# A change to a kernel

A Trainium2 kernel in Tile for eight cores. Each change is traced through the code before it is run; then its result is given, and at the end why.

## The inputs

From the reference program:

~~~python
D_MODEL = 1024
BATCH = 1
SEQ = 1024
DEPTH = 1
MIX_WIDTH = D_MODEL
SGU_WIDTH = MIX_WIDTH // 2
SGU_GROUPS = 8
SGU_GROUP_DIM = SGU_WIDTH // SGU_GROUPS
CHUNK = 128
DIFF_WIDTH = MIX_WIDTH - SGU_WIDTH
DIFF_HEADS = 4
DIFF_HEAD_DIM = DIFF_WIDTH // (2 * DIFF_HEADS)
DIFF_V_DIM = 2 * DIFF_HEAD_DIM
Q_BLOCK = 128
REL_BUCKETS = 32
REL_MAX_DIST = 128
PEER_HEADS = 8
PEER_N_KEYS = 128
PEER_EXPERTS = PEER_N_KEYS * PEER_N_KEYS
PEER_TOPK = 16
PEER_KEY_DIM = 256
PEER_HALF = PEER_KEY_DIM // 2
PEER_TOKEN_BLOCK = 128
IN_COLS = 2 * SGU_WIDTH + 3 * DIFF_WIDTH
N_ADA = 6
EPS = 1e-6
kernel_name = "hybrid_sgu_diffattn_peer_block"
_drawn_inputs = setup_float32
def setup_float32(seed: int = 0) -> dict:
    key = jax.random.key(0)
    ks = jax.random.split(key, 20)
    f32 = jnp.float32
    D = D_MODEL
    nrm = lambda k, shape, s: jax.random.normal(k, shape, f32) * s
    return {
        "x": nrm(ks[0], (BATCH, SEQ, D), 1.0),
        "c": nrm(ks[1], (BATCH, D), 1.0),
        "w_ada": nrm(ks[2], (DEPTH, D, N_ADA * D), 0.5 * D ** -0.5),
        "b_ada": nrm(ks[3], (DEPTH, N_ADA * D), 0.01),
        "norm_g": 1.0 + nrm(ks[4], (DEPTH, 4, D), 0.05),
        "w_in": nrm(ks[5], (DEPTH, D, IN_COLS), D ** -0.5),
        "sgu_ln_g": 1.0 + nrm(ks[6], (DEPTH, SGU_WIDTH), 0.05),
        "sgu_ln_b": nrm(ks[7], (DEPTH, SGU_WIDTH), 0.01),
        "sgu_w": nrm(ks[8], (DEPTH, SGU_GROUPS, CHUNK, CHUNK), CHUNK ** -0.5),
        "sgu_b": 1.0 + nrm(ks[9], (DEPTH, SGU_GROUPS, CHUNK), 0.1),
        "diff_lambda": nrm(ks[10], (DEPTH, 4, DIFF_HEAD_DIM), 0.1),
        "diff_subln_g": 1.0 + nrm(ks[11], (DEPTH, DIFF_V_DIM), 0.05),
        "rel_bias": nrm(ks[12], (REL_BUCKETS, DIFF_HEADS), 0.5),
        "w_out": nrm(ks[13], (DEPTH, MIX_WIDTH, D), MIX_WIDTH ** -0.5),
        "peer_w_query": nrm(ks[14], (DEPTH, D, PEER_HEADS * PEER_KEY_DIM), D ** -0.5),
        "peer_sub_keys": nrm(ks[15], (DEPTH, PEER_HEADS, 2, PEER_N_KEYS, PEER_HALF), PEER_HALF ** -0.5),
        "peer_u": nrm(ks[16], (DEPTH, PEER_EXPERTS, D), D ** -0.5),
        "peer_v": nrm(ks[17], (DEPTH, PEER_EXPERTS, D), D ** -0.5),
    }
def setup_float32(seed=0):
    import zlib
    import numpy as np
    out = dict(_drawn_inputs(seed))
    spreads = {}
    factors = {'sgu_ln_b': 5.417}
    for name, (base, spread) in spreads.items():
        noise = np.random.default_rng([zlib.crc32(name.encode()), seed]).standard_normal(out[name].shape)
        drawn = base * np.exp(spread * noise) if base else spread * noise
        out[name] = __import__('jax').numpy.asarray(drawn.astype(out[name].dtype))
    for name, factor in factors.items():
        out[name] = (out[name] * factor).astype(out[name].dtype)
    return out
def setup_inputs():
    return {k: jnp.asarray(v).astype(jnp.bfloat16) for k, v in setup_float32(0).items()}
~~~

## The kernel

This version passes the check below.

~~~python
import math
import numpy as np
import concourse.bass as bass
from concourse import mybir
F32 = mybir.dt.float32
F16 = mybir.dt.float16
BF16 = mybir.dt.bfloat16
U16 = mybir.dt.uint16
I32 = mybir.dt.int32
ALU = mybir.AluOpType
ACT = mybir.ActivationFunctionType
AX = mybir.AxisListType
ALL = ("core_a", "core_b", "hbm")
GROUPS = [list(range(8))]
EPS = 1e-6
MASKED = -60000.0
def input_shard_spec():
    return {
        "x": (None, ALL, None),
        "peer_u": (None, ALL, None),
        "peer_w_query": (None, None, ALL),
        "peer_sub_keys": (None, ALL, None, None, None),
        "peer_v": (None, ALL, None),
    }
def _bucket_onehot():
    n = np.maximum(np.arange(-1023, 1024), 0)
    nf = np.maximum(n, 1).astype(np.float32)
    large = 16 + (np.log(nf / np.float32(16)) / np.float32(math.log(8.0)) * np.float32(16)).astype(np.int32)
    b = np.where(n < 16, n, np.minimum(large, 31))
    e = np.zeros((33, 2048), np.float16)
    for i in range(2047):
        d = 1023 - i
        if d >= 0:
            e[b[d + 1023], i] = 1.0
        else:
            e[32, i] = 1.0
    return e
def kernel(tc, ins, outs):
    with tc.manual_schedule():
        _body(tc, ins, outs)
def _body(tc, ins, outs):
    nc = tc.nc
    V, S, P, PE, SY = nc.vector, nc.scalar, nc.gpsimd, nc.tensor, nc.sync
    pid = SY.partition_id()
    x_d = ins["x"][0]
    wada_d = ins["w_ada"][0]
    win_d = ins["w_in"][0]
    wout_d = ins["w_out"][0]
    wq_d = ins["peer_w_query"][0]
    sk_d = ins["peer_sub_keys"][0]
    u_d = ins["peer_u"][0]
    v_d = ins["peer_v"][0]
    out_d = outs[0][0]
    eye = np.eye(128, dtype=np.float16)
    c_eye = nc.inline_tensor(eye, name="c_eye")
    c_anti = nc.inline_tensor(np.ascontiguousarray(eye[::-1]), name="c_anti")
    c_bkt = nc.inline_tensor(_bucket_onehot(), name="c_bkt")
    c_tri = nc.inline_tensor(np.triu(np.ones((128, 128), np.float16)), name="c_tri")
    c_ind = nc.inline_tensor(np.kron(np.eye(8), np.ones((1, 64))).astype(np.float16), name="c_ind")
    msk = (np.arange(128)[:, None] // 32 == np.arange(16)[None, :] % 8 // 2).astype(np.float32)
    c_msk = nc.inline_tensor(msk, name="c_msk")
    lr_d = nc.dram_tensor("lr_scratch", [4, 1152], F16)
    gr_d = nc.dram_tensor("gr_scratch", [16, 128], F16)
    pool = tc.alloc_tile_pool(name="main", bufs=1)
    placed = []
    reserved = {}
    def T(shape, dt, name, a=0, b=99):
        size = 2 if dt in (F16, BF16, U16) else 4
        for n in shape[1:]:
            size *= n
        off = place(name, (size + 63) // 64 * 64, a, b)
        return pool.tile(shape, dt, name=name, tag=name, offset=off)
    def place(name, size, a, b):
        if name in reserved:
            return reserved[name]
        off = 0
        for o, e in sorted((o, o + z) for o, z, f, l in placed if f <= b and a <= l):
            if off + size <= o:
                break
            off = max(off, e)
        assert off + size <= 207 * 1024, (name, off, size)
        placed.append((off, size, a, b))
        return off
    K = 1024
    for n, z, f, l in (
        ("UT", 32 * K, 1, 9), ("wq", 4 * K, 3, 6), ("vsb", 32 * K, 7, 11), ("act", 32 * K, 6, 11), ("win", 24 * K, 0, 3), ("wing", 16 * K, 1, 3),
        ("grecv0", 8 * K, 8, 11), ("grecv1", 8 * K, 8, 11), ("grecv2", 8 * K, 8, 11), ("grecv3", 8 * K, 8, 11),
        ("h2all0", 8 * K, 5, 9), ("h2all1", 8 * K, 5, 9), ("gsend0", 8 * K, 8, 8), ("gsend1", 8 * K, 8, 8),
        ("oa0", 4 * K, 8, 8), ("oa1", 4 * K, 8, 8), ("ob0", 4 * K, 8, 8), ("ob1", 4 * K, 8, 8),
        ("grow", 4 * K, 0, 99), ("x1", 4 * K, 0, 99), ("junk", 2 * K, 0, 99), ("iot", 4 * K, 5, 8),
        ("wout", 16 * K, 0, 4), ("kall", 8 * K, 1, 3), ("vall", 8 * K, 1, 3),
    ):
        reserved[n] = place(n, z, f, l)
    ps = tc.alloc_tile_pool(name="ps", bufs=4, space=bass.MemoryType.PSUM)
    ps2 = tc.alloc_tile_pool(name="ps2", bufs=2, space=bass.MemoryType.PSUM)
    def bank(dt=F32, shape=(128, 512)):
        return ps.tile(list(shape), dt, name="bank", tag="bank")
    def bank2():
        return ps2.tile([128, 1024], F32, name="bank2", tag="bank2")
    warm = T([128, 8], F32, "warm", 0, 0)
    P.memset(warm[:], 0.0)
    smA = T([64, 128], BF16, "smA", 0, 0)
    P.memset(smA[:], 0.0)
    smB = T([64, 128], BF16, "smB", 0, 0)
    P.memset(smB[:], 0.0)
    rbx = T([33, 4], BF16, "rbx", 0, 2)
    P.memset(rbx[:], MASKED)
    mhalf = T([128, 8], F32, "mhalf")
    P.memset(mhalf[:], -0.5)
    ident = T([128, 128], F16, "ident")
    S.dma_start(out=ident[:], in_=c_eye[:])
    bada_v = ins["b_ada"][0].rearrange("(a b) -> a b", b=128)
    wada_v = wada_d.rearrange("(k p) n -> p k n", p=128)
    win_v = win_d.rearrange("(k p) n -> p k n", p=128)
    S.dma_start(out=smA[0:8, :], in_=ins["c"][0].rearrange("(a b) -> a b", b=128))
    wadaA = T([128, 8, 256], BF16, "wadaA", 0, 0)
    SY.dma_start(out=wadaA[:], in_=wada_v[:, :, bass.ds(pid * 256, 256)])
    SY.dma_start(out=smA[8:10, :], in_=bada_v[bass.ds(pid * 2, 2), :])
    xb = T([128, 1024], BF16, "xb", 0, 6)
    S.dma_start(out=xb[:], in_=x_d)
    S.dma_start(out=rbx[0:32, :], in_=ins["rel_bias"][:, :])
    ewin = T([33, 1152], F16, "ewin", 0, 2)
    SY.dma_start(out=ewin[:], in_=c_bkt[:, bass.ds((7 - pid) * 128, 1152)])
    P.dma_start(out=smB[8:40, :], in_=ins["norm_g"][0].rearrange("n (a b) -> (n a) b", b=128))
    P.dma_start(out=smB[46:47, :], in_=ins["diff_subln_g"][0:1, :])
    SY.dma_start(out=smB[42:46, :], in_=bada_v[bass.ds(pid * 4 + 16, 4), :])
    win = T([128, 8, 1536], BF16, "win", 0, 3)
    SY.dma_start(out=win[:, :, 512:768], in_=win_v[:, :, 1536:1792])
    lamb = T([128, 256], BF16, "lamb", 0, 2)
    P.dma_start(out=lamb[:], in_=ins["diff_lambda"].rearrange("o a b -> o (a b)").broadcast_to([128, 256]))
    anti = T([128, 128], F16, "anti", 0, 3)
    P.dma_start(out=anti[:], in_=c_anti[:])
    sgub = T([8, 128], BF16, "sgub", 0, 3)
    P.dma_start(out=sgub[:], in_=ins["sgu_b"][0])
    ind8 = T([8, 512], F16, "ind8", 0, 3)
    P.dma_start(out=ind8[:], in_=c_ind[:])
    S.activation(warm[:], warm[:], ACT.Tanh)
    identb = T([128, 128], BF16, "identb")
    V.tensor_copy(identb[:], ident[:])
    junk = T([128, 1024], BF16, "junk")
    st = T([128, 16], F32, "st")
    xbp = [T([128, 512], BF16, f"xbp{i}", 1, 5) for i in range(2)]
    def rstd_of(out, ms, w=1):
        P.tensor_scalar(out, ms, EPS, None, ALU.add)
        P.tensor_tensor(out, out, mhalf[:, 0:w], ALU.pow)
    tp = bank(BF16, (128, 1024))
    PE.transpose(tp[:, 0:64], smA[:], identb[0:64, 0:64])
    smt = T([128, 64], F32, "smt")
    cT = T([128, 16], F32, "cT", 0, 0)
    V.tensor_copy(cT[:], tp[:, 0:16])
    th = T([128, 8], F32, "th", 0, 0)
    S.activation(th[:], tp[:, 0:8], ACT.Tanh, scale=0.5)
    V.tensor_scalar(cT[:, 0:8], cT[:, 0:8], 0.5, None, ALU.mult)
    scT = T([128, 8], F16, "scT", 0, 4)
    V.scalar_tensor_tensor(scT[:], th[:], 1.0, cT[:, 0:8], ALU.add, ALU.mult)
    S.activation(junk[:], xb[:], ACT.Square, scale=1.0 / 32, accum_out=st[:, 0:1])
    rbh = T([33, 4], F16, "rbh", 2, 2)
    V.tensor_copy(rbh[:], rbx[:])
    def modulation(wa, n, name, bias, mark):
        mps = bank()
        for j in range(n):
            for k in range(8):
                PE.matmul(mps[:, j:j + 1], wa[:, k, j * 128:(j + 1) * 128], scT[:, k:k + 1], start=(k == 0), stop=(k == 7))
        mine = T([128, n], F32, name + "_mine", 0, 4)
        V.tensor_tensor(mine[:], mps[:, 0:n], bias, ALU.add)
        V.tensor_copy(mark, mine[0:1, 0:2])
        return mine
    def warmup(n):
        wb = bank()
        for _ in range(n):
            PE.matmul(wb[:], identb[:], xb[:, 0:512], start=True, stop=True)
    mineA = modulation(wadaA, 2, "modA", cT[:, 8:10], win[0:1, 0, 768:770])
    SY.dma_start(out=win[:, :, 768:1024], in_=win_v[:, :, 1792:2048])
    everyA = T([128, 8, 2], F32, "modA")
    with tc.collective(replica_groups=GROUPS, shared_outs=[everyA[:]], sems=1) as cc:
        inc = cc.remote_dma_broadcast_einops(everyA[:], mineA[:], remote_sem=cc.sems[0], repeat="R p f -> S p R f")
        cc.wait_inc(cc.sems[0], inc, acquire=[everyA[:]])
    modA = everyA[:].rearrange("p r f -> p (r f)")
    lrs = T([4, 1152], F16, "lrs", 2, 2)
    lb = [bank(), bank(), bank()]
    for j in range(3):
        PE.matmul(lb[j][0:4, 0:384], rbh[:], ewin[:, j * 384:j * 384 + 384], start=True, stop=True)
    V.tensor_copy(lrs[:, 0:384], lb[0][0:4, 0:384])
    S.copy(lrs[:, 384:768], lb[1][0:4, 0:384])
    S.copy(lrs[:, 768:1152], lb[2][0:4, 0:384])
    S.dma_start(out=lr_d[:, :], in_=lrs[:])
    S.dma_start(out=win[:, :, 0:512], in_=win_v[:, :, 1024:1536])
    tpb = bank(BF16, (128, 1024))
    PE.transpose(tpb[:, 0:64], smB[:], identb[0:64, 0:64])
    V.tensor_copy(smt[:], tpb[:, 0:64])
    ngT = smt[:, 8:40]
    rstd_of(st[:, 1:2], st[:, 0:1])
    dgx = T([128, 128], F16, "dgx", 0, 5)
    V.tensor_scalar(dgx[:], ident[:], st[:, 1:2], None, ALU.mult)
    warmup(2)
    tpx = [bank(), bank()]
    for k in range(8):
        PE.matmul(tpx[k // 4][:, k % 4 * 128:k % 4 * 128 + 128], xb[:, k * 128:(k + 1) * 128], dgx[:], start=True, stop=True)
    hk = [T([128, 2, 1024], F16, f"hk{i}", 2, 3) for i in range(2)]
    hk_src = [bass.AP(lr_d, i * 2304, [[1, 128], [1152, 2], [1, 1024]]) for i in range(2)]
    SY.dma_start(out=hk[0][:], in_=hk_src[0])
    warmup(4)
    def scale_T(src, dst, a, b):
        for i in range(4):
            sl = slice(i * 128, i * 128 + 128)
            V.tensor_scalar(dst[0][:, i, :], src[0][:, sl], a[:, i:i + 1], b[:, i:i + 1], ALU.mult, ALU.add)
            S.activation(dst[1][:, i, :], src[1][:, sl], ACT.Identity, bias=b[:, 4 + i:5 + i], scale=a[:, 4 + i:5 + i])
    a1c = T([128, 8], F32, "a1c", 0, 1)
    V.scalar_tensor_tensor(a1c[:], modA[:, 8:16], 1.0, ngT[:, 0:8], ALU.add, ALU.mult)
    hT = [T([128, 4, 128], F16, f"hT{i}", 1, 3) for i in range(2)]
    scale_T(tpx, hT, a1c, modA[:, 0:8])
    qT = T([128, 2, 4, 128], F16, "qT", 1, 3)
    P.memset(qT[:], 0.0)
    kT = T([128, 512], F16, "kT", 1, 3)
    kb = bank()
    for h in range(4):
        for k in range(8):
            PE.matmul(kb[:, h * 128:(h + 1) * 128], win[:, k, 512 + h * 128:640 + h * 128], hT[k // 4][:, k % 4, :], start=(k == 0), stop=(k == 7))
    S.copy(kT[:], kb[:])
    S.copy(hk[1][0:1, 0, 0:4], kT[0:1, 0:4])
    SY.dma_start(out=hk[1][:], in_=hk_src[1])
    SY.dma_start(out=win[:, :, 1024:1536], in_=win_v[:, :, 2048:2560])
    wadaB = T([128, 8, 512], BF16, "wadaB", 1, 4)
    SY.dma_start(out=wadaB[:], in_=wada_v[:, :, bass.ds(pid * 512 + 2048, 512)])
    lsum = T([128, 4], F32, "lsum", 2, 2)
    ljunk = T([128, 128], F32, "ljunk", 2, 2)
    for i in range(2):
        V.tensor_tensor(ljunk[:, 0:64], lamb[:, i * 128:i * 128 + 64], lamb[:, i * 128 + 64:i * 128 + 128], ALU.mult)
        V.tensor_reduce(lsum[:, i:i + 1], ljunk[:, 0:64], AX.X, ALU.add)
    S.activation(lsum[:, 2:4], lsum[:, 0:2], ACT.Exp)
    nlam = T([128, 1], F32, "nlam")
    V.scalar_tensor_tensor(nlam[:], lsum[:, 3:4], -0.2, lsum[:, 2:3], ALU.add, ALU.subtract)
    subg = T([128, 1], F32, "subg", 0, 4)
    V.tensor_scalar(subg[:], smt[:, 46:47], 0.8, None, ALU.mult)
    kall = T([128, 8, 512], F16, "kall", 1, 3)
    vall = T([128, 8, 512], F16, "vall", 1, 3)
    modB = everyB = T([128, 8, 4], F32, "modB")
    modB = everyB[:].rearrange("p r f -> p (r f)")
    block = tc.collective(replica_groups=GROUPS, shared_outs=[kall[:], vall[:], everyB[:]], sems=3)
    cc = block.__enter__()
    def broadcast(i, dst, src):
        inc = cc.remote_dma_broadcast_einops(dst, src, remote_sem=cc.sems[i], repeat="R p f -> S p R f")
        return lambda: cc.wait_inc(cc.sems[i], inc, acquire=[dst])
    broadcast(0, kall[:], kT[:])()
    for i in range(2):
        P.tensor_copy(
            xbp[i][:].rearrange("p (b a l) -> p a b l", b=4, a=4),
            xb[:].rearrange("p (a b l r) -> p r a b l", a=4, b=4, l=32)[:, i])
    qb = bank()
    for h in range(4):
        for k in range(8):
            PE.matmul(qb[:, h * 128:(h + 1) * 128], win[:, k, h * 128:128 + h * 128], hT[k // 4][:, k % 4, :], start=(k == 0), stop=(k == 7))
    for c in range(2):
        hp = slice(c * 64, c * 64 + 64)
        V.tensor_scalar(qT[hp, c], qb[hp, :].rearrange("p (h t) -> p h t", h=4), 0.125, None, ALU.mult)
    warmup(12)
    sguw = T([128, 8, 128], BF16, "sguw", 1, 3)
    tri = T([128, 128], F16, "tri", 1, 3)
    lnb = T([128, 2, 512], BF16, "lnb", 1, 3)
    kmask = T([128, 16], F32, "kmask", 1, 4)
    SY.dma_start(out=sguw[:], in_=ins["sgu_w"][0].rearrange("g t s -> t g s"))
    SY.dma_start(out=tri[:], in_=c_tri[:])
    SY.dma_start(out=lnb[:, 0, :], in_=ins["sgu_ln_g"][0:1, :].broadcast_to([128, 512]))
    SY.dma_start(out=lnb[:, 1, :], in_=ins["sgu_ln_b"][0:1, :].broadcast_to([128, 512]))
    SY.dma_start(out=kmask[:], in_=c_msk[:])
    wout = T([128, 8, 1024], BF16, "wout", 0, 4)
    sk = T([128, 2, 128], BF16, "sk", 1, 6)
    uns = [T([128, 8, 256], BF16, f"un{i}", 3 if i < 4 else 5, 6) for i in range(8)]
    wq = T([128, 8, 256], BF16, "wq", 3, 6)
    UT = T([128, 16, 4, 128, 2], BF16, "UT", 1, 9)
    def load_u(g):
        for a in range(4):
            SY.dma_start(
                out=uns[g][a * 32:a * 32 + 32],
                in_=u_d[g * 256:(g + 1) * 256, a * 256:(a + 1) * 256].rearrange("(m l) d -> l m d", l=32))
    def load_wq():
        for a in range(4):
            SY.dma_start(
                out=wq[a * 32:a * 32 + 32].rearrange("l (b r) n -> l b r n", b=4),
                in_=wq_d[a * 256:(a + 1) * 256].rearrange("(b l r) n -> l b r n", b=4, l=32))
    def transpose_u(et):
        src = uns[et // 2][:, et % 2 * 4:et % 2 * 4 + 4, :].bitcast(I32).rearrange("p m (b l) -> p m b l", b=4)
        dst = UT[:, et].rearrange("p b e r -> p (b e r)").bitcast(I32).rearrange("p (b m l) -> p m b l", b=4, m=4)
        V.transpose(dst, src)
    wing = T([128, 8, 1024], BF16, "wing", 1, 3)
    def later_loads():
        SY.dma_start(out=wing[:, :, 0:512], in_=win_v[:, :, 0:512])
        SY.dma_start(out=wout[:], in_=wout_d.rearrange("(k p) n -> p k n", p=128))
        SY.dma_start(out=sk[:], in_=sk_d[0].rearrange("c n k -> n c k"))
        load_wq()
        for g in range(4):
            load_u(g)
    vg = T([128, 512], F32, "vg", 2, 3)
    ug = T([128, 512], F16, "ug", 2, 3)
    bs = T([128, 8], F32, "bs", 2, 3)
    vn = T([128, 512], F32, "vn", 2, 3)
    vln = T([128, 512], F16, "vln", 2, 3)
    wsT = T([128, 8, 128], F16, "wsT", 2, 3)
    ab = T([128, 1024], F16, "ab", 2, 4)
    abT = T([128, 8, 128], F16, "abT", 3, 4)
    zb = {}
    def sgu_in(i):
        zb[i] = bank2()
        c0 = (512, 0)[i]
        for k in range(8):
            PE.matmul(zb[i][:, 0:512], hT[k // 4][:, k % 4, :], wing[:, k, c0:c0 + 512], start=(k == 0), stop=(k == 7))
        S.activation((vg, ug)[i][:], zb[i][:, 0:512], ACT.Gelu_apprx_tanh)
    def sgu_norm():
        V.bn_stats(bs[:, 0:6], vg[:])
        V.bn_aggr(st[:, 2:4], bs[:, 0:6])
        rstd_of(st[:, 4:5], st[:, 3:4])
        V.scalar_tensor_tensor(vn[:], vg[:], st[:, 2:3], lnb[:, 0, :], ALU.subtract, ALU.mult)
    def sgu_norm2():
        V.scalar_tensor_tensor(vln[:], vn[:], st[:, 4:5], lnb[:, 1, :], ALU.mult, ALU.add)
    def sgu_w():
        tps = bank(BF16, (128, 1024))
        for g in range(8):
            PE.transpose(tps[:, g * 128:(g + 1) * 128], sguw[:, g, :], identb[:])
        V.tensor_tensor(wsT[:], tps[:].rearrange("p (g t) -> p g t", g=8), tri[:].unsqueeze(1).broadcast_to([128, 8, 128]), ALU.mult)
    def sgu_mix():
        mx = bank()
        PE.matmul(mx[:], sgub[:], ind8[:], start=True, stop=False)
        for g in range(8):
            PE.matmul(mx[:, g * 64:(g + 1) * 64], wsT[:, g, :], vln[:, g * 64:(g + 1) * 64], start=False, stop=(g == 7))
        V.tensor_tensor(ab[:, 0:512], mx[:], ug[:], ALU.mult)
    def sgu_T():
        tpg = bank(F16, (128, 1024))
        for k in range(4):
            PE.transpose(tpg[:, k * 128:(k + 1) * 128], ab[:, k * 128:(k + 1) * 128], ident[:])
        S.copy(abT[:, 0:4, :], tpg[:, 0:512].rearrange("p (k t) -> p k t", k=4))
    pp = [T([128, 1024], F16, f"pp{i}", 3, 3) for i in range(6)]
    dd = [T([128, 128], F16, f"dd{i}", 3, 3) for i in range(6)]
    aa = [T([128, 512], F16, f"aa{i}", 3, 3) for i in range(4)]
    nms = [T([128, 4], F32, f"nm{i}", 3, 3) for i in range(8)]
    so = T([128, 8], F32, "so", 3, 3)
    lbs = {}
    def logits(u):
        h, c = u // 2, u % 2
        lb2 = lbs[u] = bank2()
        for hf in range(2):
            sl = slice(hf * 512, hf * 512 + 512)
            PE.matmul(lb2[:, sl], anti[:], hk[h // 2][:, h % 2, sl], start=True, stop=False)
            PE.matmul(
                lb2[:, sl], qT[:, c, h, :], kall[:, hf * 4:hf * 4 + 4, h * 128:(h + 1) * 128],
                start=False, stop=True,
            )
        V.tensor_reduce(nms[u][:, 0:1], lb2[:], AX.X, ALU.max, negate=True)
        S.activation(pp[u % 6][:], lb2[:], ACT.Exp, bias=nms[u][:, 0:1], accum_out=nms[u][:, 1:2])
    def diag(u):
        nm, d = nms[u], dd[u % 6]
        V.reciprocal(nm[:, 2:3], nm[:, 1:2])
        if u % 2 == 0:
            V.tensor_scalar(d[:], ident[:], nm[:, 2:3], None, ALU.mult)
        else:
            V.tensor_scalar(d[:], ident[:], nm[:, 2:3], nlam[:, 0:1], ALU.mult, ALU.mult)
    obs_ = {}
    def combine(h, hf):
        at = bank()
        for b in range(4):
            j = hf * 4 + b
            for c in range(2):
                u = 2 * h + c
                PE.matmul(at[:, b * 128:(b + 1) * 128], pp[u % 6][:, j * 128:(j + 1) * 128], dd[u % 6][:], start=(c == 0), stop=(c == 1))
        ats = aa[(2 * h + hf) % 4]
        S.copy(ats[:], at[:])
    def pv(h):
        if h == 0:
            obs_[0] = bank()
        ob = obs_[0]
        for j in range(8):
            src = aa[(2 * h + j // 4) % 4]
            PE.matmul(
                ob[:, h * 128:(h + 1) * 128], src[:, (j % 4) * 128:(j % 4 + 1) * 128],
                vall[:, j, h * 128:(h + 1) * 128], start=(j == 0), stop=(j == 7),
            )
        S.activation(junk[:, h * 128:(h + 1) * 128], ob[:, h * 128:(h + 1) * 128], ACT.Square, scale=128.0 ** -0.5, accum_out=so[:, h:h + 1])
        rstd_of(so[:, 4 + h:5 + h], so[:, h:h + 1])
    def norm_head(h):
        V.tensor_scalar(ab[:, 512 + h * 128:640 + h * 128], obs_[0][:, h * 128:(h + 1) * 128], so[:, 4 + h:5 + h], None, ALU.mult)
    def head_T(lo, hi):
        tph = bank(F16, (128, 1024))
        for h in range(lo, hi):
            PE.transpose(tph[:, h * 128:(h + 1) * 128], ab[:, 512 + h * 128:640 + h * 128], ident[:])
        S.activation(
            abT[:, 4 + lo:4 + hi, :], tph[:, lo * 128:hi * 128].rearrange("p (h t) -> p h t", t=128), ACT.Copy, scale=subg[:, 0:1])
    skT = T([128, 2, 128], BF16, "skT", 1, 6)
    def keys_T():
        tpk = bank(BF16, (128, 1024))
        for c in range(2):
            PE.transpose(tpk[:, c * 128:(c + 1) * 128], sk[:, c, :], identb[:])
        V.tensor_copy(skT[:], tpk[:, 0:256].rearrange("p (c n) -> p c n", c=2))
    selr = T([128, 4, 128], F32, "selr", 2, 4)
    for q in range(4):
        P.tensor_copy(
            selr[:, q].rearrange("p (a l) -> p a l", a=4),
            ident[:, q // 2 * 64:q // 2 * 64 + 64].rearrange("p (l r) -> p r l", r=2)[:, q % 2].unsqueeze(1).broadcast_to([128, 4, 32]))
    ones16 = T([128, 128], F16, "ones16", 3, 6)
    P.memset(ones16[:], 1.0)
    grow = T([128, 2, 1024], F16, "grow")
    gd = [T([128, 8, 128], F16, "gd0", 3, 4), T([128, 8, 128], F16, "gd1", 5, 6)]
    def gate_rows(i):
        for hf in range(2):
            gp = bank()
            PE.matmul(gp[:], ones16[:], gd[i][:, hf * 4:hf * 4 + 4, :], start=True, stop=True)
            S.copy(grow[:, i, hf * 512:hf * 512 + 512], gp[:])
    def combine_pair(h):
        combine(h, 0)
        combine(h, 1)
    woutv = wout[:].rearrange("p k (m r) -> p r k m", r=2)
    def ymm(yb, ks, first, last):
        for k in ks:
            for n in range(2):
                PE.matmul(yb[n][:, 0:512], abT[:, k, :], woutv[:, n, k], start=(k == first), stop=(k == last))
    logits(0)
    logits(1)
    logits(2)
    diag(0)
    logits(3)
    diag(1)
    vv = T([128, 512], F16, "vv", 1, 3)
    vb = bank()
    for k in range(8):
        PE.matmul(vb[:], hT[k // 4][:, k % 4, :], win[:, k, 1024:1536], start=(k == 0), stop=(k == 7))
    V.tensor_copy(vv[:], vb[:])
    V.tensor_copy(wing[0:1, 0, 512:516], vv[0:1, 0:4])
    SY.dma_start(out=wing[:, :, 512:1024], in_=win_v[:, :, 512:1024])
    wait_v = broadcast(1, vall[:], vv[:])
    combine_pair(0)
    logits(4)
    diag(2)
    diag(3)
    mineB = modulation(wadaB, 4, "modB", smt[:, 42:46], wing[0:1, 0, 0:2])
    wait_modB = broadcast(2, everyB[:], mineB[:])
    later_loads()
    combine_pair(1)
    logits(5)
    diag(4)
    wait_v()
    pv(0)
    sgu_w()
    logits(6)
    diag(5)
    norm_head(0)
    combine_pair(2)
    logits(7)
    diag(6)
    pv(1)
    diag(7)
    norm_head(1)
    wait_modB()
    block.__exit__(None, None, None)
    asc = T([128, 2, 8], F32, "asc", 3, 6)
    V.scalar_tensor_tensor(asc[:, 0, :], modB[:, 16:24], 1.0, ngT[:, 16:24], ALU.add, ALU.mult)
    V.tensor_copy(asc[:, 1, :], modB[:, 8:16])
    gcol = T([128, 16], F16, "gcol", 3, 6)
    V.tensor_tensor(gcol[:, 0:8], modB[:, 0:8], ngT[:, 8:16], ALU.mult)
    V.tensor_tensor(gcol[:, 8:16], modB[:, 24:32], ngT[:, 24:32], ALU.mult)
    P.tensor_tensor(gd[0][:], ident[:].unsqueeze(1).broadcast_to([128, 8, 128]), gcol[:, 0:8].unsqueeze(2).broadcast_to([128, 8, 128]), ALU.mult)
    sgu_in(0)
    sgu_norm()
    combine_pair(3)
    pv(2)
    sgu_in(1)
    sgu_norm2()
    norm_head(2)
    pv(3)
    gate_rows(0)
    sgu_mix()
    head_T(0, 3)
    norm_head(3)
    sgu_T()
    pb = bank()
    for q in range(4):
        PE.matmul(
            pb[:, q * 16:q * 16 + 16], selr[:, q], asc[:].rearrange("p v k -> p (v k)"), start=True, stop=True)
    pmx = T([128, 4, 16], F32, "pmx", 3, 6)
    V.tensor_tensor(pmx[:], pb[:, 0:64].rearrange("p (q v) -> p q v", q=4), kmask[:].unsqueeze(1).broadcast_to([128, 4, 16]), ALU.mult)
    a2p = T([128, 2, 8], F32, "a2p", 3, 6)
    for v in range(2):
        V.tensor_reduce(
            a2p[:, v].rearrange("p (h u) -> p u h", h=2), pmx[:, :, v * 8:v * 8 + 8].rearrange("p u (a h) -> p u h a", h=2), AX.X, ALU.add)
    keys_T()
    head_T(3, 4)
    yb = [bank2(), bank2()]
    ymm(yb, (4, 5, 6, 0, 1, 2, 3, 7), 4, 7)
    yg = [T([128, 4, 4, 32], F32, f"yg{i}", 4, 6) for i in range(2)]
    x1 = T([128, 1024], F32, "x1")
    x1h = [T([128, 4, 128], F16, f"x1h{i}", 4, 5) for i in range(2)]
    abl = "p (a b l) -> p a b l"
    for i in range(2):
        S.activation(junk[:, i * 512:i * 512 + 512], yb[i][:, 0:512], ACT.Square, scale=1.0 / 32, accum_out=st[:, 5 + i:6 + i])
    for i in (1, 0):
        V.tensor_tensor(
            yg[i][:].rearrange("p b a l -> p a b l"), yb[i][:, 0:512].rearrange(abl, a=4, b=4),
            grow[:, 0].rearrange("p (m r) -> p r m", r=2)[:, i].rearrange(abl, a=4, b=4), ALU.mult)
    ygf = [t[:].rearrange("p b a l -> p (b a l)") for t in yg]
    P.tensor_scalar(st[:, 6:7], st[:, 5:6], st[:, 6:7], EPS, ALU.add, ALU.add)
    P.tensor_tensor(st[:, 6:7], st[:, 6:7], mhalf[:, 0:1], ALU.pow)
    for i in (1, 0):
        V.scalar_tensor_tensor(x1h[i][:].rearrange("p b m -> p (b m)"), ygf[i], st[:, 6:7], xbp[i][:], ALU.mult, ALU.add)
        S.activation(junk[:, i * 512:i * 512 + 512], x1h[i][:].rearrange("p b m -> p (b m)"), ACT.Square, scale=1.0 / 32, accum_out=st[:, 7 + i:8 + i])
    P.tensor_scalar(st[:, 9:10], st[:, 7:8], st[:, 8:9], EPS, ALU.add, ALU.add)
    P.tensor_tensor(st[:, 9:10], st[:, 9:10], mhalf[:, 0:1], ALU.pow)
    warmup(17)
    V.tensor_scalar(dgx[:], ident[:], st[:, 9:10], None, ALU.mult)
    tp2 = [bank(), bank()]
    for k in range(8):
        PE.matmul(tp2[k // 4][:, k % 4 * 128:k % 4 * 128 + 128], x1h[k % 2][:, k // 2, :], dgx[:], start=True, stop=True)
    h2T = [T([128, 4, 128], F16, f"h2T{i}", 5, 6) for i in range(2)]
    warmup(4)
    scale_T(tp2, h2T, a2p[:, 0], a2p[:, 1])
    for et in range(8):
        transpose_u(et)
    yn = T([128, 512, 2], F32, "yn", 5, 6)
    for i in range(2):
        S.activation(
            yn[:, :, i].rearrange(abl, a=4, b=4), yg[i][:].rearrange("p b a l -> p a b l"),
            ACT.Copy, scale=st[:, 6:7])
    h2all = [T([128, 8, 512], F16, f"h2all{i}", 5, 9) for i in range(2)]
    with tc.collective(replica_groups=GROUPS, shared_outs=[t[:] for t in h2all], sems=2) as cc:
        incs = [
            cc.remote_dma_broadcast_einops(h2all[i][:], h2T[i][:].rearrange("p k t -> p (k t)"), remote_sem=cc.sems[i], repeat="R p f -> S p R f")
            for i in range(2)
        ]
        for i in range(2):
            cc.wait_inc(cc.sems[i], incs[i], acquire=[h2all[i][:]])
    TC = 16
    iot = T([128, 128, TC], F16, "iot", 5, 8)
    P.iota(iot[:], [[1, 128], [0, TC]], base=0, channel_multiplier=0, allow_small_or_imprecise_dtypes=True)
    iot16 = T([128, 16, 128], F16, "iot16", 5, 7)
    P.iota(iot16[:], [[1, 16], [0, 128]], base=0, channel_multiplier=0, allow_small_or_imprecise_dtypes=True)
    P.tensor_tensor(x1[:], yn[:].rearrange("p m r -> p (m r)"), xb[:], ALU.add)
    P.tensor_copy(uns[4][0:1, 0, 0:8], h2T[0][0:1, 0, 0:8])
    for g in range(4, 8):
        load_u(g)
    P.tensor_tensor(gd[1][:], ident[:].unsqueeze(1).broadcast_to([128, 8, 128]), gcol[:, 8:16].unsqueeze(2).broadcast_to([128, 8, 128]), ALU.mult)
    for et in range(8, 16):
        transpose_u(et)
    qqT = [T([128, 1024], BF16, f"qqT{c}", 6, 6) for c in range(2)]
    sc = T([128, 16, 128], F32, "sc", 6, 7)
    qps = [bank2(), bank2()]
    for kh in range(2):
        for c in range(2):
            for hf in range(2):
                for k in range(kh * 4, kh * 4 + 4):
                    PE.matmul(
                        qps[c][:, hf * 512:hf * 512 + 512], wq[:, k, c * 128:(c + 1) * 128],
                        h2all[kh][:, hf * 4:hf * 4 + 4, k % 4 * 128:k % 4 * 128 + 128], start=(k == 0), stop=(k == 7))
    S.copy(qqT[0][:], qps[0][:])
    V.tensor_copy(qqT[1][:], qps[1][:])
    def score(q):
        sp = bank()
        for i in range(4):
            PE.matmul(sp[:, i * 128:(i + 1) * 128], qqT[i % 2][:, (q * 2 + i // 2) * 128:(q * 2 + i // 2 + 1) * 128], skT[:, i % 2, :], start=True, stop=True)
        S.copy(sc[:, q * 4:q * 4 + 4, :], sp[:].rearrange("p (i t) -> p i t", i=4))
    act = T([128, 16, 4, 8, 32], BF16, "act", 6, 11)
    def unit(n):
        hh, et = n // 16, n % 16
        ub_ = bank()
        for k in range(8):
            PE.matmul(
                ub_[:], UT[:, et, k // 2, :, k % 2],
                h2all[k // 4][:, :, k % 4 * 128 + hh * 64:k % 4 * 128 + hh * 64 + 64],
                start=(k == 0), stop=(k == 7),
            )
        S.activation(
            act[:, et, hh * 2:hh * 2 + 2].rearrange("p c r t -> p r c t"),
            ub_[:].rearrange("p (r c t) -> p r c t", r=8, c=2), ACT.Gelu_apprx_tanh,
        )
    def experts(lo, hi):
        for n in range(lo, hi):
            unit(n)
    unit(0)
    for q in range(4):
        score(q)
    gate_rows(1)
    vsb = T([128, 16, 1024], BF16, "vsb", 7, 11)
    SY.dma_start(out=vsb[:], in_=v_d.rearrange("(t p) d -> p t d", p=128))
    NEG = -3.0e38
    s16 = T([128, 16, 16], F32, "s16", 6, 7)
    i16 = T([128, 16, 16], U16, "i16", 6, 7)
    srs = [T([128, 128], F32, f"sr{i}", 6, 7) for i in range(4)]
    def top16(vals, idxs, srcs, work):
        n = range(len(srcs))
        for i in n:
            V.max(vals[i][:, 0:8], srcs[i])
        for i in n:
            V.max_index(idxs[i][:, 0:8], vals[i][:, 0:8], srcs[i])
        for i in n:
            V.match_replace(work[i], vals[i][:, 0:8], srcs[i], NEG)
        for i in n:
            V.max(vals[i][:, 8:16], work[i])
        for i in n:
            V.max_index(idxs[i][:, 8:16], vals[i][:, 8:16], work[i])
    for hc in range(0, 16, 2):
        two = (hc, hc + 1)
        top16([s16[:, i] for i in two], [i16[:, i] for i in two], [sc[:, i, :] for i in two], [srs[i % 4][:] for i in two])
    experts(1, 15)
    i16f = T([128, 16, 16], F16, "i16f", 7, 7)
    V.tensor_copy(i16f[:], i16[:])
    s16v = s16[:].rearrange("p (h c) k -> p h c k", c=2)
    cand = T([128, 8, 112], F32, "cand", 7, 7)
    cA = cand[:, :, 0:64].rearrange("p h (a b) -> p h a b", a=4)
    cB = cand[:, :, 64:112].rearrange("p h (a b) -> p h a b", b=4)
    V.tensor_tensor(cA, s16v[:, :, 0, 0:4].unsqueeze(3).broadcast_to([128, 8, 4, 16]), s16v[:, :, 1, :].unsqueeze(2).broadcast_to([128, 8, 4, 16]), ALU.add)
    V.tensor_tensor(cB, s16v[:, :, 0, 4:16].unsqueeze(3).broadcast_to([128, 8, 12, 4]), s16v[:, :, 1, 0:4].unsqueeze(2).broadcast_to([128, 8, 12, 4]), ALU.add)
    t16 = T([128, 8, 16], F32, "t16", 7, 7)
    pos = T([128, 8, 16], U16, "pos", 7, 7)
    crs = [T([128, 112], F32, f"cr{i}", 7, 7) for i in range(4)]
    for h in range(0, 8, 2):
        two = (h, h + 1)
        top16([t16[:, i] for i in two], [pos[:, i] for i in two], [cand[:, i, :] for i in two], [crs[i % 4][:] for i in two])
    ge = T([128, 8, 16], F32, "ge", 7, 7)
    V.tensor_tensor(ge[:], t16[:], t16[:, :, 0:1].broadcast_to([128, 8, 16]), ALU.subtract)
    S.activation(ge[:], ge[:], ACT.Exp)
    experts(15, 18)
    pu = pos[:].rearrange("p h k -> p (h k)")
    dec = {n: T([128, 128], U16, n, 7, 7) for n in ("a1", "a2", "s4", "s2")}
    dcf = {n: T([128, 128], F16, n, 7, 7) for n in ("lt", "m1", "m2", "n1", "n2", "ra", "rb")}
    a1, a2, s4, s2 = (dec[n][:] for n in ("a1", "a2", "s4", "s2"))
    lt, m1, m2, n1, n2, ra, rb = (dcf[n][:] for n in ("lt", "m1", "m2", "n1", "n2", "ra", "rb"))
    V.tensor_scalar(a1, pu, 15, None, ALU.bitwise_and)
    V.tensor_scalar(a2, pu, 3, None, ALU.bitwise_and)
    V.tensor_scalar(s4, pu, 4, None, ALU.logical_shift_right)
    V.tensor_scalar(s2, pu, 2, None, ALU.logical_shift_right)
    V.tensor_scalar(lt, pu, 64.0, None, ALU.is_lt)
    V.tensor_tensor(m1, s4, s2, ALU.subtract)
    V.tensor_tensor(n1, a1, a2, ALU.subtract)
    V.scalar_tensor_tensor(m2, m1, 12.0, lt, ALU.add, ALU.mult)
    V.tensor_tensor(n2, n1, lt, ALU.mult)
    V.scalar_tensor_tensor(ra, s2, -12.0, m2, ALU.add, ALU.add)
    V.tensor_tensor(rb, n2, a2, ALU.add)
    i16v = i16f[:].rearrange("p (h c) k -> p h c k", c=2)
    psend = T([128, 8, 3, 16], F16, "psend", 7, 7)
    eqs = [T([128, 16, 128], F16, f"eq{ci}", 7, 7) for ci in range(2)]
    for ci, src in ((0, ra), (1, rb)):
        V.tensor_tensor(eqs[ci][:], src.unsqueeze(1).broadcast_to([128, 16, 128]), iot16[:], ALU.is_equal)
    for ci, eng in ((0, P), (1, V)):
        e4 = eqs[ci][:].rearrange("p j (h k) -> p j h k", h=8)
        keys = i16v[:, :, ci, :].rearrange("p h j -> p j h").unsqueeze(3).broadcast_to([128, 16, 8, 16])
        eng.tensor_tensor(e4, e4, keys, ALU.mult)
    gs = T([128, 8], F32, "gs", 7, 7)
    V.tensor_reduce(gs[:], ge[:], AX.X, ALU.add)
    V.reciprocal(gs[:], gs[:])
    V.tensor_tensor(psend[:, :, 2, :], ge[:], gs[:].unsqueeze(2).broadcast_to([128, 8, 16]), ALU.mult)
    for ci in (1, 0):
        e = eqs[ci]
        for w in (8, 4, 2):
            V.tensor_tensor(e[:, 0:w], e[:, 0:w], e[:, w:2 * w], ALU.add)
        V.tensor_tensor(psend[:, :, ci, :], e[:, 0].rearrange("p (r k) -> p r k", r=8), e[:, 1].rearrange("p (r k) -> p r k", r=8), ALU.add)
    precv = T([128, 8, 3, 16], F16, "precv", 7, 7)
    with tc.collective(replica_groups=GROUPS, shared_outs=[precv[:]], sems=1) as cc:
        inc = cc.remote_dma_broadcast_einops(
            precv[:].rearrange("p r a k -> p r (a k)"), psend[:].rearrange("p r a k -> p r (a k)"),
            remote_sem=cc.sems[0], rearrange="R p S f -> S p R f")
        cc.wait_inc(cc.sems[0], inc, acquire=[precv[:]])
    pin = T([128, 3, 8, 16], F16, "pin", 7, 7)
    V.tensor_copy(pin[:], precv[:].rearrange("p r a k -> p a r k"))
    tpi = bank(F16, (128, 1024))
    for a in range(3):
        PE.transpose(tpi[:, a * 128:(a + 1) * 128], pin[:, a].rearrange("p r k -> p (r k)"), ident[:])
    pT = T([128, 3, 128], F16, "pT", 7, 8)
    V.tensor_copy(pT[:], tpi[:, 0:384].rearrange("p (a t) -> p a t", a=3))
    grecv = [T([128, 8, 16, 32], F16, f"grecv{i}", 8, 11) for i in range(4)]
    gsend = [T([128, 8, 16, 32], F16, f"gsend{i}", 8, 8) for i in range(2)]
    oas = [T([128, 128, TC], F16, f"oa{i}", 8, 8) for i in range(2)]
    obs = [T([128, 128, TC], F16, f"ob{i}", 8, 8) for i in range(2)]
    def gates(j):
        pc, tcn = j // 2, j % 2
        gsn = gsend[pc % 2]
        t0 = j * TC
        oa, obb = oas[tcn], obs[tcn]
        V.tensor_tensor(oa[:], pT[:, 0, t0:t0 + TC].unsqueeze(1).broadcast_to([128, 128, TC]), iot[:], ALU.is_equal)
        V.tensor_tensor(obb[:], pT[:, 1, t0:t0 + TC].unsqueeze(1).broadcast_to([128, 128, TC]), iot[:], ALU.is_equal)
        V.tensor_tensor(obb[:], pT[:, 2, t0:t0 + TC].unsqueeze(1).broadcast_to([128, 128, TC]), obb[:], ALU.mult)
        for q in range(2):
            gbk = bank2()
            for i in range(8):
                PE.matmul(gbk[:, i * 128:(i + 1) * 128], obb[:, :, q * 8 + i], oa[:, :, q * 8 + i], start=True, stop=True)
            tl = tcn * TC + q * 8
            S.copy(
                gsn[:, :, :, tl:tl + 8].rearrange("p r i t -> p (r i) t"),
                gbk[:].rearrange("p (t i) -> p i t", t=8),
            )
        if tcn == 1:
            with tc.collective(replica_groups=GROUPS, shared_outs=[grecv[pc][:]], sems=1) as cc:
                inc = cc.remote_dma_broadcast_einops(
                    grecv[pc][:].rearrange("p r i t -> p r (i t)"), gsn[:].rearrange("p r i t -> p r (i t)"),
                    remote_sem=cc.sems[0], rearrange="R p S f -> S p R f")
                cc.wait_inc(cc.sems[0], inc, acquire=[grecv[pc][:]])
    after = {20 + 4 * j // 3: j for j in range(8)}
    for n in range(18, 32):
        experts(n, n + 1)
        if n in after:
            gates(after[n])
    for pc in range(4):
        for e in range(0, 16, 8):
            V.tensor_tensor(act[:, e:e + 8, pc], act[:, e:e + 8, pc], grecv[pc][:].rearrange("p r i t -> p i r t")[:, e:e + 8], ALU.mult)
    yT = T([128, 8, 128], BF16, "yT", 10, 12)
    P.memset(yT[:], 0.0)
    cuts = [(0, 0, 8), (1, 0, 8), (2, 0, 8), (3, 0, 6), (3, 6, 8)]
    ysend = [T([128, 8, 32 * (c[2] - c[1])], BF16, f"ysend{i}", 10, 12) for i, c in enumerate(cuts)]
    yrecv = [T([128, 8, 32 * (c[2] - c[1])], BF16, f"yrecv{i}", 10, 12) for i, c in enumerate(cuts)]
    yg2 = T([128, 1024], F32, "yg2", 10, 12)
    xo = [T([128, 512], BF16, f"xo{n}", 10, 12) for n in range(2)]
    xall = [T([128, 8, 512], BF16, f"xall{n}", 10, 12) for n in range(2)]
    s3 = T([128, 8], F32, "s3", 10, 12)
    yrow = {}
    def vgroup(pc, dch):
        vb_ = bank()
        for et in range(16):
            PE.matmul(vb_[:, 0:256], vsb[:, et, dch * 128:(dch + 1) * 128], act[:, et, pc], start=(et == 0), stop=(et == 15))
        e = pc + (pc == 3 and dch >= 6)
        dl = dch - cuts[e][1]
        S.copy(ysend[e][:, :, dl * 32:dl * 32 + 32], vb_[:, 0:256].rearrange("p (r t) -> p r t", r=8))
    def exchange(e):
        pc, lo, hi = cuts[e]
        with tc.collective(replica_groups=GROUPS, shared_outs=[yrecv[e][:]], sems=1) as cc:
            inc = cc.remote_dma_broadcast_einops(yrecv[e][:], ysend[e][:], remote_sem=cc.sems[0], rearrange="R p S f -> S p R f")
            cc.wait_inc(cc.sems[0], inc, acquire=[yrecv[e][:]])
        with nc.allow_low_precision("sum of eight partial outputs, kept in fp32 inside"):
            V.tensor_reduce(
                yT[:, lo:hi, pc * 32:pc * 32 + 32],
                yrecv[e][:].rearrange("p r (d t) -> p d t r", d=hi - lo), AX.X, ALU.add)
    out_v = out_d.rearrange("(r c p) d -> c p r d", r=8, c=4)
    def rows(e):
        pc, lo, hi = cuts[e]
        if lo == 0:
            yrow[pc] = bank2()
        yr = yrow[pc]
        pr = slice(pc * 32, pc * 32 + 32)
        sl = slice(lo * 128, hi * 128)
        for d in range(lo, hi):
            PE.matmul(yr[:, d * 128:(d + 1) * 128], yT[:, d, :], identb[:], start=True, stop=True)
        ss = s3[pr, 0:1] if lo == 0 else s3[pr, 1:2]
        S.activation(junk[pr, sl], yr[pr, sl], ACT.Square, scale=1.0 / 32, accum_out=ss)
        V.tensor_tensor(yg2[pr, sl], yr[pr, sl], grow[pr, 1, sl], ALU.mult)
        if hi < 8:
            return
        if lo > 0:
            P.tensor_tensor(s3[pr, 0:1], s3[pr, 0:1], s3[pr, 1:2], ALU.add)
        P.tensor_scalar(s3[pr, 2:3], s3[pr, 0:1], EPS, None, ALU.add)
        P.tensor_tensor(s3[pr, 3:4], s3[pr, 2:3], mhalf[pr, 0:1], ALU.pow)
        halves = [slice(0, 512), slice(512, 1024)]
        for n, h in enumerate(halves):
            V.scalar_tensor_tensor(xo[n][pr, :], yg2[pr, h], s3[pr, 3:4], x1[pr, h], ALU.mult, ALU.add)
        with tc.collective(replica_groups=GROUPS, shared_outs=[t[pr] for t in xall], sems=2) as cc:
            incs = [cc.remote_dma_broadcast_einops(xall[n][pr], xo[n][pr, :], remote_sem=cc.sems[n], repeat="R p f -> S p R f") for n in range(2)]
            for n in range(2):
                cc.wait_inc(cc.sems[n], incs[n], acquire=[xall[n][pr]])
        for n, h in enumerate(halves):
            SY.dma_start(out=out_v[pc][:, :, h], in_=xall[n][pr])
    done = {7: 0, 15: 1, 23: 2, 29: 3, 31: 4}
    for g in range(32):
        vgroup(g // 8, g % 8)
        if g in (10, 18, 26):
            rows(g // 8 - 1)
        if g in done:
            exchange(done[g])
    rows(3)
    rows(4)
    for pl in (ps2, ps, pool):
        pl.release()
~~~

## The check

Each version is built for the chip and then run in the instruction-level simulator with its race detector on. The run must end, and the outputs must be finite and agree with the reference within bounds. A version can fail by a data race, a semaphore race, a deadlock, NaN or inf, wrong values, a read of memory that it has not written, or a refusal by the build. The simulator fills memory that was never written with NaN and refuses most reads of bytes that still belong to an earlier tile. Tile gives a tile its slot at its first write; tiles of one tag take their slots in the order in which the code first writes them, while other ready work may be reordered; a deadlock over slots is found when the kernel is built.

## Change 1, to the kernel above

~~~diff
--- before.py
+++ after.py
@@ -83,7 +83,7 @@
         return off
     K = 1024
     for n, z, f, l in (
-        ("UT", 32 * K, 1, 9), ("wq", 4 * K, 3, 6), ("vsb", 32 * K, 7, 11), ("act", 32 * K, 6, 11), ("win", 24 * K, 0, 3), ("wing", 16 * K, 1, 3),
+        ("UT", 32 * K, 5, 9), ("wq", 4 * K, 3, 6), ("vsb", 32 * K, 7, 11), ("act", 32 * K, 6, 11), ("win", 24 * K, 0, 3), ("wing", 16 * K, 1, 3),
         ("grecv0", 8 * K, 8, 11), ("grecv1", 8 * K, 8, 11), ("grecv2", 8 * K, 8, 11), ("grecv3", 8 * K, 8, 11),
         ("h2all0", 8 * K, 5, 9), ("h2all1", 8 * K, 5, 9), ("gsend0", 8 * K, 8, 8), ("gsend1", 8 * K, 8, 8),
         ("oa0", 4 * K, 8, 8), ("oa1", 4 * K, 8, 8), ("ob0", 4 * K, 8, 8), ("ob1", 4 * K, 8, 8),
@@ -221,7 +221,8 @@
     SY.dma_start(out=hk[1][:], in_=hk_src[1])
     SY.dma_start(out=win[:, :, 1024:1536], in_=win_v[:, :, 2048:2560])
     wadaB = T([128, 8, 512], BF16, "wadaB", 1, 4)
-    SY.dma_start(out=wadaB[:], in_=wada_v[:, :, bass.ds(pid * 512 + 2048, 512)])
+    wing = T([128, 8, 1024], BF16, "wing", 1, 3)
+    SY.dma_start(out=wing[:, :, 512:1024], in_=win_v[:, :, 512:1024])
     lsum = T([128, 4], F32, "lsum", 2, 2)
     ljunk = T([128, 128], F32, "ljunk", 2, 2)
     for i in range(2):
@@ -253,7 +254,7 @@
     for c in range(2):
         hp = slice(c * 64, c * 64 + 64)
         V.tensor_scalar(qT[hp, c], qb[hp, :].rearrange("p (h t) -> p h t", h=4), 0.125, None, ALU.mult)
-    warmup(12)
+    warmup(4)
     sguw = T([128, 8, 128], BF16, "sguw", 1, 3)
     tri = T([128, 128], F16, "tri", 1, 3)
     lnb = T([128, 2, 512], BF16, "lnb", 1, 3)
@@ -267,7 +268,6 @@
     sk = T([128, 2, 128], BF16, "sk", 1, 6)
     uns = [T([128, 8, 256], BF16, f"un{i}", 3 if i < 4 else 5, 6) for i in range(8)]
     wq = T([128, 8, 256], BF16, "wq", 3, 6)
-    UT = T([128, 16, 4, 128, 2], BF16, "UT", 1, 9)
     def load_u(g):
         for a in range(4):
             SY.dma_start(
@@ -282,10 +282,10 @@
         src = uns[et // 2][:, et % 2 * 4:et % 2 * 4 + 4, :].bitcast(I32).rearrange("p m (b l) -> p m b l", b=4)
         dst = UT[:, et].rearrange("p b e r -> p (b e r)").bitcast(I32).rearrange("p (b m l) -> p m b l", b=4, m=4)
         V.transpose(dst, src)
-    wing = T([128, 8, 1024], BF16, "wing", 1, 3)
     def later_loads():
-        SY.dma_start(out=wing[:, :, 0:512], in_=win_v[:, :, 0:512])
-        SY.dma_start(out=wout[:], in_=wout_d.rearrange("(k p) n -> p k n", p=128))
+        wout_v = wout_d.rearrange("(k p) n -> p k n", p=128)
+        for k in (4, 0):
+            SY.dma_start(out=wout[:, k:k + 4, :], in_=wout_v[:, k:k + 4, :])
         SY.dma_start(out=sk[:], in_=sk_d[0].rearrange("c n k -> n c k"))
         load_wq()
         for g in range(4):
@@ -300,11 +300,12 @@
     abT = T([128, 8, 128], F16, "abT", 3, 4)
     zb = {}
     def sgu_in(i):
-        zb[i] = bank2()
+        zb[i] = bank()
         c0 = (512, 0)[i]
         for k in range(8):
-            PE.matmul(zb[i][:, 0:512], hT[k // 4][:, k % 4, :], wing[:, k, c0:c0 + 512], start=(k == 0), stop=(k == 7))
-        S.activation((vg, ug)[i][:], zb[i][:, 0:512], ACT.Gelu_apprx_tanh)
+            PE.matmul(zb[i][:], hT[k // 4][:, k % 4, :], wing[:, k, c0:c0 + 512], start=(k == 0), stop=(k == 7))
+    def sgu_gelu(i):
+        S.activation((vg, ug)[i][:], zb[i][:], ACT.Gelu_apprx_tanh)
     def sgu_norm():
         V.bn_stats(bs[:, 0:6], vg[:])
         V.bn_aggr(st[:, 2:4], bs[:, 0:6])
@@ -330,7 +331,7 @@
         S.copy(abT[:, 0:4, :], tpg[:, 0:512].rearrange("p (k t) -> p k t", k=4))
     pp = [T([128, 1024], F16, f"pp{i}", 3, 3) for i in range(6)]
     dd = [T([128, 128], F16, f"dd{i}", 3, 3) for i in range(6)]
-    aa = [T([128, 512], F16, f"aa{i}", 3, 3) for i in range(4)]
+    aa = [T([128, 512], F16, f"aa{i}", 3, 3) for i in range(8)]
     nms = [T([128, 4], F32, f"nm{i}", 3, 3) for i in range(8)]
     so = T([128, 8], F32, "so", 3, 3)
     lbs = {}
@@ -361,14 +362,14 @@
             for c in range(2):
                 u = 2 * h + c
                 PE.matmul(at[:, b * 128:(b + 1) * 128], pp[u % 6][:, j * 128:(j + 1) * 128], dd[u % 6][:], start=(c == 0), stop=(c == 1))
-        ats = aa[(2 * h + hf) % 4]
+        ats = aa[2 * h + hf]
         S.copy(ats[:], at[:])
     def pv(h):
         if h == 0:
             obs_[0] = bank()
         ob = obs_[0]
         for j in range(8):
-            src = aa[(2 * h + j // 4) % 4]
+            src = aa[2 * h + j // 4]
             PE.matmul(
                 ob[:, h * 128:(h + 1) * 128], src[:, (j % 4) * 128:(j % 4 + 1) * 128],
                 vall[:, j, h * 128:(h + 1) * 128], start=(j == 0), stop=(j == 7),
@@ -413,40 +414,53 @@
                 PE.matmul(yb[n][:, 0:512], abT[:, k, :], woutv[:, n, k], start=(k == first), stop=(k == last))
     logits(0)
     logits(1)
+    diag(0)
     logits(2)
-    diag(0)
+    diag(1)
     logits(3)
-    diag(1)
+    combine_pair(0)
     vv = T([128, 512], F16, "vv", 1, 3)
     vb = bank()
     for k in range(8):
         PE.matmul(vb[:], hT[k // 4][:, k % 4, :], win[:, k, 1024:1536], start=(k == 0), stop=(k == 7))
     V.tensor_copy(vv[:], vb[:])
-    V.tensor_copy(wing[0:1, 0, 512:516], vv[0:1, 0:4])
-    SY.dma_start(out=wing[:, :, 512:1024], in_=win_v[:, :, 512:1024])
+    V.tensor_copy(wadaB[0:1, 0, 0:4], vv[0:1, 0:4])
+    SY.dma_start(out=wadaB[:], in_=wada_v[:, :, bass.ds(pid * 512 + 2048, 512)])
+    SY.dma_start(out=wing[:, :, 0:512], in_=win_v[:, :, 0:512])
     wait_v = broadcast(1, vall[:], vv[:])
-    combine_pair(0)
+    diag(2)
     logits(4)
-    diag(2)
     diag(3)
-    mineB = modulation(wadaB, 4, "modB", smt[:, 42:46], wing[0:1, 0, 0:2])
-    wait_modB = broadcast(2, everyB[:], mineB[:])
-    later_loads()
     combine_pair(1)
     logits(5)
     diag(4)
+    logits(6)
+    sgu_in(0)
+    diag(5)
+    logits(7)
     wait_v()
     pv(0)
+    combine_pair(2)
+    diag(6)
     sgu_w()
-    logits(6)
-    diag(5)
     norm_head(0)
-    combine_pair(2)
-    logits(7)
-    diag(6)
     pv(1)
+    norm_head(1)
+    mineB = modulation(wadaB, 4, "modB", smt[:, 42:46], wout[0:1, 4, 0:2])
+    wait_modB = broadcast(2, everyB[:], mineB[:])
+    later_loads()
     diag(7)
-    norm_head(1)
+    sgu_gelu(0)
+    sgu_norm()
+    combine_pair(3)
+    pv(2)
+    sgu_norm2()
+    norm_head(2)
+    pv(3)
+    sgu_in(1)
+    sgu_gelu(1)
+    head_T(0, 3)
+    norm_head(3)
     wait_modB()
     block.__exit__(None, None, None)
     asc = T([128, 2, 8], F32, "asc", 3, 6)
@@ -456,18 +470,8 @@
     V.tensor_tensor(gcol[:, 0:8], modB[:, 0:8], ngT[:, 8:16], ALU.mult)
     V.tensor_tensor(gcol[:, 8:16], modB[:, 24:32], ngT[:, 24:32], ALU.mult)
     P.tensor_tensor(gd[0][:], ident[:].unsqueeze(1).broadcast_to([128, 8, 128]), gcol[:, 0:8].unsqueeze(2).broadcast_to([128, 8, 128]), ALU.mult)
-    sgu_in(0)
-    sgu_norm()
-    combine_pair(3)
-    pv(2)
-    sgu_in(1)
-    sgu_norm2()
-    norm_head(2)
-    pv(3)
-    gate_rows(0)
     sgu_mix()
-    head_T(0, 3)
-    norm_head(3)
+    head_T(3, 4)
     sgu_T()
     pb = bank()
     for q in range(4):
@@ -480,9 +484,8 @@
         V.tensor_reduce(
             a2p[:, v].rearrange("p (h u) -> p u h", h=2), pmx[:, :, v * 8:v * 8 + 8].rearrange("p u (a h) -> p u h a", h=2), AX.X, ALU.add)
     keys_T()
-    head_T(3, 4)
     yb = [bank2(), bank2()]
-    ymm(yb, (4, 5, 6, 0, 1, 2, 3, 7), 4, 7)
+    ymm(yb, (4, 5, 6, 7, 0, 1, 2, 3), 4, 3)
     yg = [T([128, 4, 4, 32], F32, f"yg{i}", 4, 6) for i in range(2)]
     x1 = T([128, 1024], F32, "x1")
     x1h = [T([128, 4, 128], F16, f"x1h{i}", 4, 5) for i in range(2)]
@@ -508,6 +511,7 @@
         PE.matmul(tp2[k // 4][:, k % 4 * 128:k % 4 * 128 + 128], x1h[k % 2][:, k // 2, :], dgx[:], start=True, stop=True)
     h2T = [T([128, 4, 128], F16, f"h2T{i}", 5, 6) for i in range(2)]
     warmup(4)
+    UT = T([128, 16, 4, 128, 2], BF16, "UT", 5, 9)
     scale_T(tp2, h2T, a2p[:, 0], a2p[:, 1])
     for et in range(8):
         transpose_u(et)
@@ -536,7 +540,7 @@
     P.tensor_tensor(gd[1][:], ident[:].unsqueeze(1).broadcast_to([128, 8, 128]), gcol[:, 8:16].unsqueeze(2).broadcast_to([128, 8, 128]), ALU.mult)
     for et in range(8, 16):
         transpose_u(et)
-    qqT = [T([128, 1024], BF16, f"qqT{c}", 6, 6) for c in range(2)]
+    qqT = [T([128, 1024], F16, f"qqT{c}", 6, 6) for c in range(2)]
     sc = T([128, 16, 128], F32, "sc", 6, 7)
     qps = [bank2(), bank2()]
     for kh in range(2):
~~~

### Trace

1. The diff in order.
 - Reservation table: `UT` lifetime goes from 1..9 to 5..9.
 - `wing` is created early. Its columns 512:1024 load where `wadaB` used to load.
 - `warmup(12)` becomes `warmup(4)`.
 - The early `UT` and later `wing` creations are removed. `later_loads` drops the `wing` load and splits `wout` in two, k=4..7 first.
 - `sgu_in` takes one `bank()` instead of `bank2()`. The Gelu moves into `sgu_gelu`.
 - `aa` grows from 4 to 8 tiles, indexed `2 * h + hf`.
 - The attention sequence is reordered. The `wadaB` DMA comes after a marker copy from `vv`, and modulation B marks `wout[0:1, 4, 0:2]`.
 - After the collective block, the lines `sgu_in(0)` through `gate_rows(0)` are deleted, and `head_T` and `norm_head` move.
 - `ymm` order becomes 4..7, 0..3 with last 3.
 - `UT` is created before `scale_T`.
 - `qqT` becomes F16.

2. `UT` placement. It is placed first at 0..32K, live 5..9. `wq` (3..6) overlaps that life and goes to 32K..36K. `win` (0..3) can now take 0..24K, and `wing` goes to 36K..52K. Is `win` still read when `UT` is first written? Its last reader is the `vb` loop, `win[:, k, 1024:1536]`, long before `transpose_u(0)`. The other tiles ending at phase 4 (`wadaB`, `wout`, `selr`, `ab`, `abT`) have their last reads in `modulation`, `ymm`, the `pb` matmuls and `head_T`, all written before `transpose_u`. Phases 1 to 4 lose 32K and phase 3 gains four `aa` tiles of 1 KiB, so space shrinks there. Closed.

3. Early loads. `wing[:, :, 512:1024]` is loaded before `sgu_in(0)`, which uses `c0 = 512`. `wing[:, :, 0:512]` is loaded after `vv`, before `sgu_in(1)`. `V.tensor_copy(wadaB[0:1, 0, 0:4], vv[0:1, 0:4])` is a tracked write that the full `wadaB` DMA then replaces, and modulation B follows. Its marker in `wout` row k=4 is replaced by the `wout[:, 4:8, :]` DMA in `later_loads`. All eight k rows are loaded by (4, 0). Each name has a writer before its real reads.

4. PSUM. There are four `bank` slots and two pairs, eight banks in all. `zb[0]` is held from `sgu_in(0)` to `sgu_gelu(0)`, and `obs_[0]` from `pv(0)` to `norm_head(3)`. Between them `combine_pair(2)`, `sgu_w` and modulation B need further banks. Could the tag run dry? Two slots stay free and each short-lived bank is released by its own copy: `S.copy(ats[:], at[:])`, the `wsT` product, or the `mine` addition. If slots rotated strictly, `sgu_w` would wait for a later Gelu. However, the passing code already holds `obs_[0]` across more than four later `bank()` tiles, so rotation cannot be strict, and two free slots suffice. `zb[1]` comes after `sgu_gelu(0)` releases `zb[0]`. No cycle is found.

5. Attention indices. `aa[2 * h + hf]` runs 0,1 for h=0 and 6,7 for h=3, and `pv` reads `aa[2 * h + j // 4]`, the same pairs. `pp` and `dd` have six tiles: `logits(6)` reuses `pp[0]` after `combine_pair(0)`, and `logits(7)` reuses `pp[1]`. `diag(6)` reuses `dd[0]` and `diag(7)` reuses `dd[1]`, also after that pair. `combine_pair(1)` needs u=2,3, with `diag(2)` and `diag(3)` above it. `combine_pair(2)` needs 4,5 and `combine_pair(3)` needs 6,7, all present. `wait_v()` precedes `pv(0)`. Closed.

6. SGU order. `sgu_gelu(0)` writes `vg`, then `sgu_norm`, then `sgu_norm2` writes `vln`. `sgu_gelu(1)` writes `ug`. `sgu_w` writes `wsT`. `sgu_mix` reads all of these afterwards, and `sgu_T` follows it. `head_T(0, 3)` follows `norm_head(2)`, and `head_T(3, 4)` follows `norm_head(3)`. All of `abT` is written before `ymm`. Its start is at k=4 and its stop at k=3, the first and last of the new tuple. The Trainium skill's PSUM page says the first matmul of an accumulation group clears the written bits and overwrites, which matches this start flag.

7. `qqT` in F16 is copied from fp32 PSUM and used as stationary against the BF16 `skT`. The kernel already pairs F16 `hT` with BF16 `win`, both 2-byte types. `qqT` keeps its 2 KiB per tile, so space does not move.

8. The removed block, name by name. `sgu_in(0)`, `sgu_norm()`, `combine_pair(3)`, `pv(2)`, `sgu_in(1)`, `sgu_norm2()`, `norm_head(2)`, `pv(3)`, `head_T(0, 3)` and `norm_head(3)` all reappear earlier. Does `gate_rows(0)` reappear? The added lines contain none. Between the hunk at old 480 (net −1, new 484 start) and the hunk at old 508 (new 511), the offset is +3 throughout, so nothing is inserted in the unprinted stretch. The only remaining call is `gate_rows(1)`, after the scores.

9. Consequence. `gate_rows(i)` holds the only writer of the tile: `S.copy(grow[:, i, hf * 512:hf * 512 + 512], gp[:])`. With i=1 it writes only `grow[:, 1]`, and later than the read. The `yg` loop still multiplies `yb[i]` by `grow[:, 0].rearrange("p (m r) -> p r m", r=2)[:, i]`. For i=1 that reads the 512 odd columns of row 0, for i=0 the even ones, on all 128 partitions.

10. Could another tile have left finite data there under that name? `grow` is reserved at `("grow", 4 * K, 0, 99)`, a lifetime overlapping every other, so `place` gives its 4 KiB to nobody else. `P.tensor_tensor(gd[0][:], ...)` still prepares the diagonal, but no matmul consumes `gd[0]`. The read is the first access of the tile, before it has any write at all. The bytes are unwritten on every schedule; if the read were let through, NaN would enter `yg`, `x1h` and the output.

11. Weighing. The moved DMAs, banks and lifetimes close. The certain fault is the lost `gate_rows(0)`: the `yg` product reads `grow[:, 0]`, which nothing writes. It is met as a read of never-written memory, with NaN as the alternative symptom of the same read. The forecast is a failure by an unwritten read.

Verdict before the run: it reads memory that it has not written, or goes out of bounds (chance of passing: 3 in 100).

### Result

The version read memory that it had not written, or went out of bounds.

~~~text
concourse.bass_interp.WorkerFailure: Worker process crashed during simulation: 1 (exit code 1), 5 (exit code 1)
Worker 1 raised RuntimeError: Attempt to read data for sbuf tensor grow_408 (id: 105) accessed memory that's uninitialized
(The other workers' errors are in this exception's `raised`, and on stderr.)
~~~

## Trying a fix

Steps 8 and 9 found it: the message's uninitialized `grow_408` is the tile `grow`, whose row 0 lost its writer with the deleted `gate_rows(0)`. That call must return after `gd[0]` and before the `yg` product; after `sgu_T()` the attention banks are already released.

~~~diff
--- before.py
+++ after.py
@@ -474,4 +474,5 @@
     head_T(3, 4)
     sgu_T()
+    gate_rows(0)
     pb = bank()
     for q in range(4):
~~~

`gate_rows(0)` fills both halves of `grow[:, 0]` from `gd[0]` before the `yg` loop reads them. Its two short-lived banks come after `norm_head(3)`, the last reader of `obs_[0]`, and are released by their own copies, and no SBUF tile is added. The first run got past the build, so the placements already hold. The remaining risk is a later fault that the unwritten read hid, such as the F16 `qqT` or a race. Chance of passing: 90 in 100.

The patched version passed the check.

The run confirms that restoring `gate_rows(0)` after `sgu_T()` meets the check; the patched version was not run on a chip. This cures the fault, because `grow[:, 0]` again holds the gates built from `gd[0]` before the `yg` product reads it. Of the change only the deletion of `gate_rows(0)` is taken back, and the check asks for no other mending. The reordered loads, `aa` tiles and F16 `qqT` passed together; no run tested one of them alone.

## Why change 1 failed

The rule that decides the case is the check's stated refusal of a read of memory that the kernel has not written. Before the change, `gate_rows(0)` stood between `pv(3)` and `sgu_mix()`, after `gd[0]` was built and before the `yg` loop, and so kept that read safe. The result on a chip would be wrong too (not run): by the code, the gate factor would be whatever bytes lay in SBUF, and `x1h`, `x1` and the output would follow from them.

The trace in hindsight. The forecast was right, and steps 8 to 10 decided it: the roll call of the removed block, the single writer, the read before any write.

Step 2 is wrong about `ab`: its last read is in `sgu_T`, after `head_T(3, 4)`. Its list also leaves out phase-4 tiles such as `scT`, `subg`, `kmask` and `gd0`. The conclusion stands, because the accesses to these are also written before `transpose_u`.

Step 6 is wrong that `sgu_mix` reads all the tiles it lists: `vg` is read only in `sgu_norm`, while `sgu_mix` reads `vln`, `ug` and `wsT`. The order it finds still holds.

Step 4's "two free slots suffice" rests on an inference about rotation, drawn from the passing kernel, which strict rotation would have deadlocked. The patched version keeps the changed order, adds two short-lived banks after `sgu_T()`, and built and passed, so no deadlock arises. That pass also settles the space, `qqT` and marker doubts for the check.

To carry over. When a block of calls is removed and re-added elsewhere, tick off every removed call against the added lines, and for each one missing find whether any bytes still read have lost a write that the read needs.
